# A change to a kernel

A Trainium2 kernel in Tile. Each change is traced through the code before it is run; then its result is given, and at the end why.

## The inputs

From the reference program:

~~~python
D_MODEL = 1024
BATCH = 1
SEQ = 2048
DEPTH = 1
DEC_BATCH = 8
DEC_SEQ = 8
PAST_LEN = 4096
PAGE_SIZE = 128
HEAD_DIM = 64
ATT_HEADS = (D_MODEL // 2) // HEAD_DIM
ATT_KV_HEADS = ATT_HEADS // 4
ATT_GROUP = ATT_HEADS // ATT_KV_HEADS
WINDOW = 128
ATT_BLOCK = WINDOW
ROPE_THETA = 10000.0
GLA_HEADS = 4
GLA_DK = (D_MODEL // 4) // GLA_HEADS
GLA_DV = (D_MODEL // 2) // GLA_HEADS
GLA_RANK = 16
GLA_GATE_TEMP = 16.0
GLA_CHUNK = 16
D_FF = 4 * D_MODEL
ATT_WIDTH = ATT_HEADS * HEAD_DIM
KV_WIDTH = ATT_KV_HEADS * HEAD_DIM
GLA_KW = GLA_HEADS * GLA_DK
GLA_VW = GLA_HEADS * GLA_DV
MIX_WIDTH = ATT_WIDTH + GLA_VW
IN_WIDTH = ATT_WIDTH + 2 * KV_WIDTH + 2 * GLA_KW + 2 * GLA_VW + GLA_RANK
EPS = 1e-6
kernel_name = "hymba_swa_sink_gla_sandwich_step"
_drawn_inputs = setup_inputs
def setup_inputs(seed: int = 0) -> dict:
    key = jax.random.key(seed)
    ks = jax.random.split(key, 20)
    nrm = jax.random.normal
    f32 = jnp.float32
    return {
        "x_prompt": nrm(ks[0], (BATCH, SEQ, D_MODEL), f32),
        "x_sample": nrm(ks[1], (DEC_BATCH, DEC_SEQ, D_MODEL), f32),
        "cache_k": nrm(ks[2], (DEPTH, DEC_BATCH, WINDOW, ATT_KV_HEADS, HEAD_DIM), f32),
        "cache_v": nrm(ks[3], (DEPTH, DEC_BATCH, WINDOW, ATT_KV_HEADS, HEAD_DIM), f32),
        "state_gla": nrm(ks[4], (DEPTH, DEC_BATCH, GLA_HEADS, GLA_DK, GLA_DV), f32),
        "w_in": nrm(ks[5], (DEPTH, D_MODEL, IN_WIDTH), f32) * D_MODEL ** -0.5,
        "w_gk2": nrm(ks[6], (DEPTH, GLA_RANK, GLA_KW), f32) * GLA_RANK ** -0.5,
        "b_gk": 0.02 * nrm(ks[7], (DEPTH, GLA_KW), f32),
        "g_gla": 1.0 + 0.05 * nrm(ks[8], (DEPTH, GLA_DV), f32),
        "sinks": 0.5 * nrm(ks[9], (DEPTH, ATT_HEADS), f32),
        "w_out": nrm(ks[10], (DEPTH, MIX_WIDTH, D_MODEL), f32) * MIX_WIDTH ** -0.5,
        "g_mix_pre": 1.0 + 0.05 * nrm(ks[11], (DEPTH, D_MODEL), f32),
        "g_mix_post": 1.0 + 0.05 * nrm(ks[12], (DEPTH, D_MODEL), f32),
        "g_ffn_pre": 1.0 + 0.05 * nrm(ks[13], (DEPTH, D_MODEL), f32),
        "g_ffn_post": 1.0 + 0.05 * nrm(ks[14], (DEPTH, D_MODEL), f32),
        "w_up": nrm(ks[15], (DEPTH, D_MODEL, D_FF), f32) * D_MODEL ** -0.5,
        "w_down": nrm(ks[16], (DEPTH, D_FF, D_MODEL), f32) * D_FF ** -0.5,
    }
def setup_inputs(seed=0):
    import zlib
    import numpy as np
    out = dict(_drawn_inputs(seed))
    spreads = {}
    factors = {'b_gk': 6.329, 'sinks': 8.0}
    for name, (base, spread) in spreads.items():
        noise = np.random.default_rng([zlib.crc32(name.encode()), seed]).standard_normal(out[name].shape)
        drawn = base * np.exp(spread * noise) if base else spread * noise
        out[name] = jnp.asarray(drawn.astype(out[name].dtype))
    for name, factor in factors.items():
        out[name] = (out[name] * factor).astype(out[name].dtype)
    return out
~~~

## The kernel

This version passes the check below. Parts that the changes do not touch are left out, as marked.

~~~python
# ... lines 1 to 5 stand in the diff
import concourse.tile as tile
from concourse import mybir
from concourse.masks import make_identity
from concourse._compat import with_exitstack
F32 = mybir.dt.float32
F32R = mybir.dt.float32r
U8 = mybir.dt.uint8
# ... lines 13 to 15 left out
PSUM = bass.MemoryType.PSUM
DRAM = bass.MemoryType.DRAM
P = 128
D = 1024
KT = D // P
T = 2048
NB = T // P
DB, DT = 8, 8
NS = DB * DT
W = 128
HD = 64
# ... lines 27 to 30 left out
NTILE = NB + 1
A_W = 768
A_N = 384
# ... lines 34 to 36 left out
LEVELS = (1, 2, 4, 8, 16, 32, 64)
NL = len(LEVELS)
S_LEVELS = (4, 2, 1)
SL = len(S_LEVELS)
FC = 256
# ... lines 42 to 50 left out
G_EARLY, G_LATE = (3, 0), (1, 2)
A_FILL = ((11, 2, 0), (10, 0, 2), (10, 0, 0), (12, 1, 0))
A_LEAD, A_SPLIT, A_PL_FIRST = 14, (2, 1, 0, 0), ()
A_PLAN = [(name, (int(at[0]), at[1])) for name, at in dict(
    first="1B", hi1="3B", x1="1B", lo1="0A", x0="0C", rest="3A", lo0="3A", junk="2A", turn="1A", rstd="1A", vl="3B"
).items()]
G_FIRST = (0, 1)
G_NEXT = (NB, *range(2, NB))
# ... lines 59 to 64 stand in the diff
def _level_tables(n, seg, levels):
    p = np.arange(n)
    k, t = p[:, None], p[None, :]
    same = (k // seg) == (t // seg)
    cols, masks = [], []
    for b in levels:
        start = t // (2 * b) * (2 * b)
        right = (t % (2 * b)) >= b
        cols.append(np.where(right, (k >= start + b) & (k <= t), (k > t) & (k < start + b)))
        mask = ((k // (2 * b)) == (t // (2 * b))) & ((k % (2 * b)) < b)
        masks.append(mask[:, right[0]])
    cols.append(same & (k <= t))
# ... lines 77 to 92 left out
    _, suf, msk = _level_tables(P, P, LEVELS)
# ... lines 94 to 113 left out
def f32(ap):
    return ap.bitcast(F32)
class InOrder:
    def __init__(self, tc, engine):
        self.tc, self.engine, self.last = tc, engine, None
    def __getattr__(self, name):
        call = getattr(self.engine, name)
        def queued(*a, **k):
            ins = call(*a, **k)
            if self.last is not None:
                how = mybir.DependencyInfo(mybir.DependencyClass.NoSync, mybir.DependencyReason.DATA)
                self.tc.add_manual_dep(ins.ins, self.last, how, reason="in order")
# ... lines 126 to 129 left out
def hybrid_step_kernel(ctx: ExitStack, tc: tile.TileContext, I, O):
# ... lines 131 to 146 left out
    te, ac, dv = (InOrder(tc, engine) for engine in (nc.tensor, nc.scalar, nc.vector))
# ... lines 148 to 150 left out
        return ps.tile(shape, F32, tag=kind, name=name, bufs=1 if kind in "de" else 2)
# ... lines 152 to 156 left out
    cpool = ctx.enter_context(tc.tile_pool(name="cpool", bufs=1))
# ... lines 158 to 170 left out
    rstd_all = cpool.tile([P, NTILE], F32, name="rstd_all")
    def bcast(pool, src, n, name):
        t = pool.tile([P, n], F32, name=name)
        nc.sync.dma_start(t, src.partition_broadcast(P))
        return t
# ... lines 176 to 184 left out
    def split_copy(hi, lo, src, vector=nc.vector):
        nc.scalar.activation(hi, src, AF.Copy)
        vector.tensor_tensor(lo, src, f32(hi), op=ALU.subtract)
    def split_gained(wh, wl, raw, k):
        g = gcol[:, k : k + 1]
        ac.activation(wh, raw, AF.Copy, scale=g)
        dv.scalar_tensor_tensor(wl, raw, g, f32(wh), op0=ALU.mult, op1=ALU.subtract)
    def load_raw(stg, k, c0, n, name, tag="w_raw", bufs=2):
        raw = stg.tile([P, n], F32, tag=tag, name=f"{name}_raw{k}", bufs=bufs)
        nc.sync.dma_start(raw, w_in[k * P : (k + 1) * P, c0 : c0 + n])
        return raw
    def three(ps, lh, ll, rh, rl, first, last, engine=nc.tensor):
        engine.matmul(ps, lh, rh, start=first, stop=False)
        engine.matmul(ps, lh, rl, start=False, stop=False)
        engine.matmul(ps, ll, rh, start=False, stop=last)
    gcol = cpool.tile([P, KT], F32, name="gcol")
    with nc.allow_non_contiguous_dma(reason="a column of gains"):
        nc.sync.dma_start(gcol, I["g_mix_pre"][0].rearrange("(k p) -> p k", p=P))
    gw = {}
    def g_width(c):
        return G_AT[c + 1] - G_AT[c]
# ... lines 206 to 212 left out
    def split_gw(c, k, raw):
        hi, lo = (t[:, k, : g_width(c)] for t in gw[c][1:])
# ... lines 215 to 219 left out
        nc.gpsimd.tensor_tensor(lo, raw, f32(hi), op=ALU.subtract)
# ... lines 221 to 228 left out
    kp = open_pool("consts")
    sp = open_pool("a_s")
    sp.tile([P, 8], F32, name="a_edge")
    gxTs, ropes, xs_in, xTs, proj, qks, rots, heads, vals = {}, {}, {}, {}, {}, {}, {}, {}, {}
# ... lines 233 to 247 left out
        pt = bank([P, 4, P], kind, f"xT_{i}_{h}")
        for k in range(4):
            te.transpose(pt[:, k, :n], xs_in[i][:n, (h * 4 + k) * P : (h * 4 + k + 1) * P], ident[:n, :n])
        hi, lo = (t[:, kk, :n] for t in xTs[i])
# ... lines 252 to 272 left out
        cc = slice(c * A_N, (c + 1) * A_N)
# ... lines 274 to 281 left out
        ac.activation(out, src, AF.Copy, scale=rstd_all[: rows(i), i : i + 1])
    def take_first(i):
        n = rows(i)
        qks[i] = sp.tile([P, 10, HD], F32, tag="qk", name=f"qk_{i}", bufs=2)
# ... lines 286 to 304 left out
        rs = rstd_all[:n, i : i + 1]
        return lambda: dv.scalar_tensor_tensor(vl, vps, rs, f32(vh), op0=ALU.mult, op1=ALU.subtract)
    def rotate(i, engine=nc.gpsimd):
        n = rows(i)
        qk, rope = qks.pop(i), ropes.pop(i)
# ... lines 310 to 329 left out
    half_of = slice(HD), slice(HD, P)
    def heads_T(i):
# ... lines 332 to 363 left out
        def lo(r):
# ... lines 365 to 379 left out
    def unit(i, r, jj, mo):
        nkt = min(i + 1, 2)
        nk = nkt * P
        rr = half_of[r]
# ... lines 384 to 427 left out
        both, hi, lo = ([v[:, r, u] for v in vs] for u in (slice(2), 0, 1))
        both = [v.rearrange("p u d -> p (u d)") for v in both]
# ... lines 430 to 449 left out
    def sample_unit(c, r, cached, kcs, mo):
        yield
        qs, kns = heads[NB]
        rr = slice(r * HD, (r + 1) * HD)
# ... lines 454 to 462 left out
        for b4 in range(4):
            b = c * 4 + b4
            lq = qs[rr, b].rearrange("p j t -> p (j t)")
            o_ = slice(b4 * 32, b4 * 32 + 32)
# ... lines 467 to 479 left out
        ac.activation(s, s, AF.Exp, bias=neg, accum_out=den)
# ... lines 481 to 485 left out
        pt = bank([P, 2, P], "c", f"spt_{r}_{c}")
# ... lines 487 to 495 left out
        for b4 in range(4):
            o_ = slice(b4 * 32, b4 * 32 + 32)
# ... lines 498 to 511 left out
    gps, projected = {}, set()
    def projecting(i, xT, chunks, act=nc.scalar):
        n = rows(i)
        for c in chunks:
# ... lines 516 to 518 left out
            for k in range(KT):
                for u, (x, w) in enumerate(products):
                    te.matmul(
                        p_[:, : g_width(c)], x[:, k, :], w[:, k, : g_width(c)],
                        start=k + u == 0, stop=k == KT - 1 and u == len(products) - 1,
                    )
                    yield
            if i not in gps:
                gps[i] = gp_pool.tile([P, G_W], F32, tag="gp", name=f"gp_{i}", bufs=2)
# ... lines 528 to 538 stand in the diff
    def load_cache(name, c):
        t = sp.tile([P, 4, P], F32, tag=f"cache_{name}", name=f"c{name}_{c}", bufs=1)
        nc.sync.dma_start(t, I[f"cache_{name}"][0, c * 4 : c * 4 + 4].rearrange("b w h d -> w b (h d)"))
        return t
    def load_consts():
        raw = [gp_pool.tile([P, G_W], F32, tag="gp", name=f"c_raw{u}", bufs=2) for u in range(2)]
        nc.sync.dma_start(raw[0][:, :P], I["c_suf"])
        nc.sync.dma_start(raw[1][:, : I["c_rest"].shape[1]], I["c_rest"])
        suf = kp.tile([P, P], F32R, name="c_suf")
        nc.vector.tensor_copy(suf, raw[0][:, :P])
        at = [0]
        def part(n, shape, dtype):
            t = kp.tile([n, *shape], dtype, name=f"c_{at[0]}")
            w = int(np.prod(shape))
            src = raw[1][:n, at[0] : at[0] + w]
            nc.vector.tensor_copy(t.rearrange("p a b -> p (a b)") if len(shape) > 1 else t, src)
            at[0] += w
            return t
        msk = part(P, [NL, P // 2], U8)
        slev = part(NS, [(SL + 1) * NS], F32R)
        ssuf = part(NS, [NS], F32R)
        smsk = part(NS, [SL, NS // 2], U8)
        onehot = part(NS, [DB], F32)
        dmsk = kp.tile([P, P], U8, name="dmsk")
        nc.vector.tensor_copy(dmsk, ident)
# ... lines 564 to 570 stand in the diff
    sinkp = sp.tile([P, 2], F32, name="sinkp")
    def run(products, n=None):
        deque(products if n is None else islice(products, n), 0)
    def start():
# ... lines 575 to 579 left out
        def split(c, k):
            cc = slice(c * A_N, (c + 1) * A_N)
            split_gained(wh[:, k, cc], wl[:, k, cc], raws[c, k], k)
# ... lines 583 to 596 left out
        second = [project(i, 1, "b") for i in range(2)]
# ... lines 598 to 624 left out
        with nc.allow_non_contiguous_dma(reason="a few sinks"):
# ... lines 626 to 645 left out
        for left in heads_T(0).values():
# ... lines 647 to 649 left out
        te.matmul(pj, sel, sinkj, start=True, stop=True)
# ... lines 651 to 653 left out
        for _ in range(min(n, len(weights))):
# ... lines 655 to 658 left out
    early, late = (deque((c, k) for c in cs for k in range(KT)) for cs in (G_EARLY, G_LATE))
# ... lines 660 to 674 left out
    now, ahead, behind = next(queue), next(queue), iter(())
# ... lines 676 to 678 left out
    for i in range(NB):
# ... lines 680 to 691 left out
        if i == 4:
            wgk, suf, msk, slev, ssuf, smsk, dmsk, onehot, ggla = load_consts()
# ... lines 694 to 711 left out
        for u in range(4):
# ... lines 713 to 716 left out
            later = next(queue)
# ... lines 718 to 737 left out
            behind, now, ahead = now, ahead, later
    for left in todo.values():
# ... lines 740 to 742 left out
    for n in range(4):
        later = next(queue, None)
# ... lines 745 to 754 left out
        if later:
            next(later)
        run(fill, 13)
# ... lines 758 to 760 left out
        if ahead:
            next(ahead)
        next(now)
        behind, now, ahead = now, ahead, later
    next(behind)
    run(fill, 8)
    run(behind)
    store()
    run(fill)
    for name in "kv":
        win = O[f"{name}_win_sample"][0].rearrange("b w h d -> b w (h d)")
        nc.sync.dma_start(win[:, : W - DT], I[f"cache_{name}"][0][:, DT:].rearrange("b w h d -> b w (h d)"))
        nc.sync.dma_start(win[:, W - DT :], new_d[name].rearrange("(b t) d -> b t d", b=DB))
    sp.release()
    sp = open_pool("g_s")
# ... lines 776 to 793 stand in the diff
    x_first = x_place(G_NEXT[0])
    gp_s = sp.tile([P, G_W], F32, name="gp_s")
    s0_place = sp.tile([P, DB, P], F32, name="s0")
    s_dec = sp.tile([P, 2, SL + 1, NS], F32, name="s_dec")
    s_kd = sp.tile([NS, 256], F32, name="s_kd")
    s_xk = sp.tile([P, 2, SL, NS], F32, name="s_xk")
    s_xq = sp.tile([P, 2, SL, 2, NS // 2], F32, name="s_xq")
    s_qd = sp.tile([P, 2, 2, NS], F32, name="s_qd")
    s_at = sp.tile([NS, 4, NS], F32, name="s_at")
    s_oT = sp.tile([P, 4, NS], F32, name="s_oT")
    s_qk = sp.tile([P, 2, 2, NS], F32, name="s_qk")
    s_sg = sp.tile([NS, 512], F32, name="s_sg")
    s_kx = sp.tile([NS, 2, P], F32, name="s_kx")
    nc.vector.memset(s_kx[:32, 0, :], 1.0)
# ... lines 808 to 824 stand in the diff
        te.matmul(z[:n], gt[:17, :n], wgk, start=True, stop=True)
# ... lines 826 to 835 stand in the diff
        gr = gp[:n, 1024:1536]
        t = next(sgs) if n == P else s_sg
        nc.scalar.activation(t[:n], gr, AF.Abs)
        nc.scalar.activation(t[:n], t[:n], AF.Exp, scale=-1.0)
        nc.scalar.activation(t[:n], t[:n], AF.Ln, bias=1.0)
# ... lines 841 to 848 stand in the diff
        for g in range(2):
# ... lines 850 to 863 stand in the diff
        qr = halves(qk[:, :, 1, :], b)[1]
        for r in range(2):
            rr = slice(r * HD, (r + 1) * HD)
            nc.vector.tensor_tensor(
# ... lines 868 to 874 stand in the diff
            nc.scalar.activation(left, al, AF.Exp, scale=1.0 / 16)
        if 2 * b < P:
            nc.vector.tensor_tensor(al, al, br[..., b - 1 :].to_broadcast(list(al.shape)), op=ALU.add)
        nc.vector.tensor_tensor(br, br, bl[..., b - 1 :].to_broadcast(list(br.shape)), op=ALU.add)
    def put_level(at, gm, mk, b, n):
        dst = halves(at, b)[1]
        m = mk.rearrange("p (m b) -> p m b", b=b).unsqueeze(1).to_broadcast([n, 4, n // (2 * b), b])
        return nc.vector.copy_predicated(dst, m, gm.rearrange("p h (m b) -> p h m b", b=b))
    def put_diagonal(i, at, gp, n):
        pr = next(prs)
        nc.vector.scalar_tensor_tensor(pr[:n], gp[:n, 0:256], 0.125, gp[:n, 256:512], op0=ALU.mult, op1=ALU.mult)
        dg = sp.tile([P, 4], F32, tag="dg", name=f"dg_{i}", bufs=2)
        nc.vector.tensor_reduce(dg[:n], pr[:n].rearrange("p (h d) -> p h d", h=4), op=ALU.add, axis=AX.X)
        nc.vector.copy_predicated(
            at, dmsk[:n, :n].unsqueeze(1).to_broadcast([n, 4, n]), dg[:n].unsqueeze(2).to_broadcast([n, 4, n])
        )
    def finish_out(i, og_src, sg, n, kind):
# ... lines 892 to 895 left out
        rs = sp.tile([P, 4], F32, tag="ors", name=f"ors_{i}", bufs=2)
# ... lines 897 to 903 left out
        for _ in range(S_WAIT[1] if i == NB else 1):
            yield 44, True
        pt = bank([P, 4, P], kind, f"ogT_{i}")
        for h in range(4):
            te.transpose(pt[:, h, :n], og[:n, h, :], ident[:n, :n])
        if i == NB - 1:
            hi, lo = late_mix
# ... lines 911 to 916 left out
    def decayed(i, ahead=False):
        assert (i, 3) in projected
        parts = yield from decays(i, gps[i], P, ahead=ahead)
# ... lines 920 to 923 left out
        before, after = next(befores), next(afters)
        nc.vector.tensor_copy(before, tT)
        nc.gpsimd.memset(after, 0.0)
        pre[i] = *parts[1:], before, after
    def gla(i, gp, og=iter(())):
        assert {(i, 0), (i, 1)} <= projected
        lh, ll, before, after = pre.pop(i)
        next(og, None)
        qk = qk_T(i, gp, P)
        dec = next(decs)
        yield G_FILL[0] if i else 24, True
        deque(og, 0)
        kd = next(kds)
        e_ = bank([P, 256], "d", f"es_{i}")
        te.matmul(e_, suf, lh, start=True, stop=False)
# ... lines 939 to 945 stand in the diff
        with tc.issue_after(ex.ins):
# ... lines 947 to 959 stand in the diff
                yield G_GM, l0 < NL - 1
            gm = bank([P, 2, 4, P // 2], "c", f"gm_{i}_{l0}")
# ... lines 962 to 974 stand in the diff
                next(following, None)
            if l0 == NL - 1:
                ds = bank([P, 2, P], "d", f"ds_{i}")
                for h in range(4):
                    te.matmul(
                        ds[half_of[h % 2], h // 2], kd[:, h * HD : (h + 1) * HD], gv[:, h * P : (h + 1) * P],
                        start=True, stop=True,
                    )
            for l in range(l0, min(l0 + 2, NL)):
                if l == NL - 1:
                    for g in range(2):
                        hh = slice(2 * g, 2 * g + 2)
                        nc.scalar.activation(at[:HD, hh, HD:], gm[half_of[g], l - l0, hh], AF.Copy)
# ... lines 988 to 1019 stand in the diff
        state = I["state_gla"][0].rearrange("b (g h) k v -> g (h k) b v", g=2)
# ... lines 1021 to 1026 stand in the diff
        qk = qk_T(i, gp, NS, "b")
        yield
        e_ = bank([P, 2, (SL + 1) * NS], "b", "se")
        for g in range(2):
            te.matmul(e_[:, g], lh[:NS, g * P : (g + 1) * P], slev, start=True, stop=False)
            te.matmul(e_[:, g], ll[:NS, g * P : (g + 1) * P], slev, start=False, stop=True)
        nc.scalar.activation(s_dec.rearrange("p g l t -> p g (l t)"), e_, AF.Exp, scale=1.0 / 16)
        yield
        e_ = bank([P, 256], "b", "ses")
        te.matmul(e_[:NS], ssuf, lh[:NS], start=True, stop=False)
        te.matmul(e_[:NS], ssuf, ll[:NS], start=False, stop=True)
        nc.scalar.activation(s_kd, e_[:NS], AF.Exp, scale=1.0 / 16)
        nc.vector.tensor_tensor(s_kd, s_kd, gp[:NS, 256:512], op=ALU.mult)
        for l, b in enumerate(S_LEVELS):
            leveled(s_xk, s_xq, s_dec, qk, l, b, NS)
        for r in range(2):
            rr = slice(r * HD, (r + 1) * HD)
            nc.vector.tensor_tensor(s_qd[rr, :, r, :], qk[rr, :, 1, :], s_dec[rr, :, SL, :], op=ALU.mult)
        put_diagonal(i, s_at, gp, NS)
        yield
        gm = bank([P, SL, 4, NS // 2], "b", "sgm")
# ... lines 1048 to 1058 left out
        for g in range(2):
# ... lines 1060 to 1066 left out
            for b2 in range(DB // 2):
                for u in range(2):
                    hot = onehot[:, b2 * 2 + u : b2 * 2 + u + 1]
                    nc.vector.tensor_scalar(s_kx[:, u], s_kd[:, g * P : (g + 1) * P], hot, None, op0=ALU.mult)
                yield
                ds = bank([P, 2, P], "b", f"sds_{g}_{b2}")
                for u in range(2):
                    for r, rr in enumerate(half_of):
                        h = 2 * g + r
                        te.matmul(ds[rr, u], s_kx[:, u, rr], gv[:, h * P : (h + 1) * P], start=True, stop=True)
                dst = s0[:, b2 * 2 : b2 * 2 + 2, :]
                nc.vector.tensor_tensor(dst, dst, ds, op=ALU.add)
            nc.sync.dma_start(O["gla_sample"][0, :, 2 * g : 2 * g + 2].rearrange("b h k v -> (h k) b v"), s0)
# ... lines 1080 to 1083 left out
        yield
        ob = bank([P, 4, P], "b", "s_ob")
        for h in range(4):
# ... lines 1087 to 1101 stand in the diff
        p_, c = gw[G_ORDER[0]][0], G_ORDER[0]
        m = p_.tile([P, 3, KT, P], F32R, tag=f"w{c}{(B_ORDER.index(i) + 1) % 2}", name=f"mt_{i}")
        ks = KT // 2 if i == NB - 1 else KT
        nc.sync.dma_start(f32(m[:, 0, :ks, :n]), mix_d[i][:, :ks])
        yield
        if i == NB:
            split_copy(m[:, 1, :, :NS], m[:, 1, :, NS:], f32(m[:, 0, :, :NS]))
            mixes[i] = m[:, 1], None
            return
        split_copy(m[:, 1, :ks, :n], m[:, 2, :ks, :n], f32(m[:, 0, :ks, :n]))
        parts = [[m[:, u, k, :n] for k in range(ks)] for u in (1, 2)]
        if i == NB - 1:
            for t, late in zip(parts, late_mix):
                t.extend(late[:, h, :] for h in range(4))
        mixes[i] = parts
    def out_projecting(te, i, banks, kinds="aabb"):
        if i not in mixes:
            deque(load_mix(i), 0)
        mh, ml = mixes.pop(i)
        for c in range(2):
            p_ = next_bank(kinds, f"out_{i}_{c}")
            cc = slice(c * 512, (c + 1) * 512)
            for k in range(KT):
                if i == NB:
                    products = [(mh[:, k], w) for w in wo[k]]
                else:
                    products = (mh[k], wo[k][0]), (mh[k], wo[k][1]), (ml[k], wo[k][0])
                for u, (x, w) in enumerate(products):
                    te.matmul(p_, x, w[:, cc], start=k + u == 0, stop=k == KT - 1 and u == len(products) - 1)
                    yield
            banks.append(p_)
    def out_proj(i):
        banks = []
        for _ in out_projecting(nc.tensor, i, banks):
            pass
        return banks
    def load_wo(ks, c):
        parts = [gw[c][0].tile([P, 3, D], F32R, tag=f"w{c}{u}", name=f"wo{u}_{c}") for u in range(2)]
        if len(ks) == 2:
            late_mix.extend(t[:, 2, :512].rearrange("p (h t) -> p h t", h=4) for t in parts)
        for n, k in enumerate(ks):
            wo[k] = [t[:, n, :] for t in parts]
            raw = raws[k % 4]
            if k < 4:
                for r in range(2):
                    e0 = r * 256 + k * HD
# ... lines 1148 to 1154 stand in the diff
        for c in range(2):
            scalar.activation(
                junk[:n, c * 512 : (c + 1) * 512], banks[c][:n], AF.Square, accum_out=ssq[:n, c : c + 1]
            )
        vector.tensor_tensor(ssq[:n, 0:1], ssq[:n, 0:1], ssq[:n, 1:2], op=ALU.add)
        rsqrt_mean(edge, ssq[:n, 3:4], ssq[:n, 0:1], n, D, vector=vector)
    def products():
        xT = {G_NEXT[0]: load_T(G_NEXT[0], x_first)}
        for i, after in zip(G_NEXT, (*G_NEXT[1:], None)):
            if after is not None:
                xT[after] = load_T(after, x_place(after))
            loads, later = iter(()), iter(())
            for c, ks in zip(G_ORDER, WO_PARTS):
                for n, _ in enumerate(projecting(i, xT[i], (c,))):
# ... lines 1169 to 1171 left out
                if after is None:
                    if c == G_ORDER[0]:
                        deque(loads, 0)
                        raws.extend(x_place("raw", (P, D), F32))
                        raws.extend((s0_place.rearrange("p b v -> p (b v)"), gp_s[:, :D]))
                    elif c == G_ORDER[1]:
                        loads = chain(first_mixes(), load_wo(ks, c))
                    else:
                        later = chain(later, load_wo(ks, c))
        deque(loads, 0)
        deque(side, 0)
        pair, third = B_ORDER[:2], B_ORDER[2]
        pairs = [(mixes.pop(i), [next_bank("aabb", f"out_{i}_{c}") for c in range(2)]) for i in pair]
# ... lines 1185 to 1192 stand in the diff
                elif k == 7 and banks is pairs[0][1]:
                    deque(loading, 0)
                for c, p_ in enumerate(banks):
                    cc = slice(c * 512, (c + 1) * 512)
                    for u, (x, w) in enumerate(((mh[k], wo[k][0]), (mh[k], wo[k][1]), (ml[k], wo[k][0]))):
                        te.matmul(
                            p_, x, w[:, cc], start=k + u == 0, stop=k == KT - 1 and u == 2, skip_group_check=True
                        )
                        yield
        for i, banks in early:
            mean_square(i, banks, raws[0])
        loading = load_mix(B_ORDER[3])
        next(loading)
        banks = []
        early.append((third, banks))
        for n, _ in enumerate(out_projecting(te, third, banks, "cc")):
            if n == KT * 3:
# ... lines 1210 to 1215 stand in the diff
    gps[NB] = gp_s
    for i in range(NB):
        parts = [gla(i, gps[i], ogs_of.pop(i - 1, iter(())))]
        if i == 0:
            parts = [(n or (12, True) for n in decayed(i)), *parts]
        for n, free in chain.from_iterable(parts):
            deque(islice(fill, n // 2), 0)
            for _ in range(free):
# ... lines 1224 to 1229 stand in the diff
    kp.release()
    gp_pool.release()
    h_pools = {p: open_pool(f"h_{p}") for p in H_EARLY}
    hs_pool = open_pool("h_s")
    H = {}
    def h_place(sb, p):
        H[p] = [h_pools[p].tile([P, KT // 2, BT], F32R, tag=f"h{p}{u}", name=f"H{p}{u}_{sb}", bufs=1) for u in range(2)]
    def open_pools(to, names, label, side="left"):
        to.update({name: open_pool(f"{label}_{name}", side) for name in names})
    def close_pools(pools, names=None):
        for name in list(pools)[::-1] if names is None else names[::-1]:
            pools.pop(name).release()
    for p in H_EARLY:
        h_place(0, p)
    U, R = {}, {}
# ... lines 1245 to 1248 left out
    def t_place(half, shape, name):
        return U["t"].tile(shape, F32, tag=f"t{half}", name=name, bufs=1)
    def sums_place(sb, j):
        sums[sb, j] = U["st1"].tile([P, 7, KT // 2, P], F32, tag="st", name=f"ht_{sb}_{j}", bufs=1)
    sums = {}
    sums_place(0, 0)
    gpost, gpre = (t_place(u, [P, D], name) for u, name in enumerate(("gpost", "gpre")))
    for t, name in ((gpost, "g_mix_post"), (gpre, "g_ffn_pre")):
        nc.sync.dma_start(t, I[name][0].partition_broadcast(P))
    def load_x(i, sync=nc.sync):
        if i == B_ORDER[-1]:
            x = s_first[:, 4:6].rearrange("p a t -> p (a t)")
# ... lines 1261 to 1267 stand in the diff
    def residual(i, banks, scalar=nc.scalar, vector=nc.vector, tensor=nc.tensor, sync=nc.sync, kinds=None):
        n = rows(i)
        at, pair = B_ORDER.index(i), i in B_ORDER[-2:]
        x = res_x.pop(i, None) or load_x(i)[0]
        ssq = ends[at % 2]
        if i == B_ORDER[-1]:
            x1 = s_second[:, 4:6].rearrange("p a t -> p (a t)")
        else:
            x1 = hs_pool.tile([P, D], F32, tag=f"h{at % 2}", name=f"x1_{i}", bufs=1)
        if i == NB:
            banks = [folded(x1[:NS, c * 512 : (c + 1) * 512], p_) for c, p_ in enumerate(banks)]
            junk = x1[NS:]
        else:
            junk = x1
        if at > 1:
            mean_square(i, banks, junk, scalar, vector)
        rs = ssq[:, 3:5]
        yield
        for c in range(2):
            cc = slice(c * 512, (c + 1) * 512)
            vector.scalar_tensor_tensor(
# ... lines 1289 to 1300 stand in the diff
        if pair:
            sums[i] = t_place(0, [P, 2, BT], "ht_last") if second else s_second[:, 2:4]
            order = (1, 0) if second else (0, 1)
        elif i < NB and not second and i:
            sums_place(sb, j)
        for h in range(2):
            kk = slice(h * 4, h * 4 + 4)
            if kinds is None:
                pt = next_bank("cdce", f"xnT_{i}_{h}")
            else:
                pt = bank([P, 512], kinds[h], f"xnT_{i}_{h}")
            pt = pt.rearrange("p (k t) -> p k t", k=4)
            for k in range(4):
                tensor.transpose(pt[:, k, :n], x1[:n, (h * 4 + k) * P : (h * 4 + k + 1) * P], ident[:n, :n])
            if i == NB:
                split_copy(xsT[:, kk, :NS], xsT[:, kk, NS:], pt[:, :, :NS], vector)
                continue
            if pair:
                scalar.activation(sums[i][:, order[h]], pt.rearrange("p k t -> p (k t)"), AF.Copy)
# ... lines 1320 to 1352 left out
        for u, raw in enumerate(h_raws[p]):
# ... lines 1354 to 1357 left out
        for u, raw in enumerate(h_raws.pop(p)):
# ... lines 1359 to 1365 left out
            (hs_pool if other else U["raw"]).tile(
                [P, KT // 2, FC], F32, tag=f"{'h' if other else 'raw'}{c}", name=f"raw{c}_{g}", bufs=1
            )
            for c in range(2)
        ]
        for c, raw in enumerate(raws[g]):
# ... lines 1372 to 1374 left out
        vector.tensor_tensor(lo, src, f32(hi), op=ALU.subtract)
# ... lines 1376 to 1383 left out
    def sums_13(g):
        (a11, a21), (a12, a22) = quarters(g)
        sums[g] = t = U["t13"].tile([P, KT // 2, 2, P], F32, tag="t", name=f"t13_{g}", bufs=1)
        dv.tensor_tensor(t[:, :, 0], a21, a22, op=ALU.add)
        dv.tensor_tensor(t[:, :, 1], a11, a21, op=ALU.subtract)
    def sums_24(g):
        (a11, a21), (a12, a22) = quarters(g)
        t = sums[g]
        dv.tensor_tensor(t[:, :, 0], t[:, :, 0], a11, op=ALU.subtract)
        dv.tensor_tensor(t[:, :, 1], a12, t[:, :, 0], op=ALU.subtract)
    def split_sums(g, n):
        halves_[g, n] = parts = [
            U[f"s{n}{'hl'[u]}"].tile([P, KT // 2, 2, P], F32R, tag="s", name=f"s{n}{u}_{g}", bufs=1) for u in range(2)
        ]
        split_by(ac, dv, *parts, sums[g])
# ... lines 1399 to 1405 stand in the diff
            split_up(0, 1, nc.scalar, nc.vector)
            (a11, a21), (a12, a22) = quarters(0)
            halves_[0, 13] = [
# ... lines 1409 to 1411 left out
            nc.vector.tensor_tensor(a21, a11, a21, op=ALU.subtract)
            for n_, src in enumerate((a22, a21)):
                split_by(nc.scalar, nc.vector, *(t[:, :, n_] for t in halves_[0, 13]), src)
            nc.vector.tensor_tensor(a22, a22, a11, op=ALU.subtract)
            nc.vector.tensor_tensor(a12, a12, a22, op=ALU.subtract)
    res = residual(*early.pop(0), sync=sy)
    run(res, 5)
    if B_ORDER[-1] not in mixes:
        deque(load_mix(B_ORDER[-1]), 0)
    mh, ml = mixes.pop(B_ORDER[-1])
    last_banks = [next_bank("aabb", f"out_{B_ORDER[-1]}_{c}") for c in range(2)]
    for k in range(KT):
        for c in range(2):
            for u, (x, w) in enumerate(((mh[k], wo[k][0]), (mh[k], wo[k][1]), (ml[k], wo[k][0]))):
# ... lines 1426 to 1450 left out
    res = residual(B_ORDER[-1], last_banks, ac, dv, te, sy, "dc")
# ... lines 1452 to 1466 left out
        if (g, at) not in SUM_AT:
# ... lines 1468 to 1479 left out
    kept, later = [], []
    def up(g, before):
        sb, fc = divmod(g, NFC)
        s = U[f"st{g % 2}"].tile([P, 7, BT], F32, tag="st", name=f"st_{g}", bufs=1) if g > 1 else (s_first, s_second)[g]
        first, more = g == 0, g + 1 < NG
        X, Z, Y, V = (bank([P, BT], kind, f"u{kind}_{g}") for kind in ("ab"[first], "c", "ba"[first], "de"[g % 2]))
        sam = bank([P, BT], "b", f"sam_{fc}") if sb == 0 else None
        for p in UP_FIRST if g < 2 else UP_ORDER:
            if 0 < p < 8:
                out = {1: X, 2: X, 5: Z, 3: Z, 7: V, 4: V, 6: Y}[p]
                hi, lo = H[p]
# ... lines 1491 to 1500 left out
            if p == 1:
# ... lines 1502 to 1522 left out
                if g == NFC - 3:
                    pairs = load_pair()
# ... lines 1525 to 1580 left out
            elif p == 8 and sb == 0:
                both = U["sam"].tile([P, FC], F32, tag="sam", name=f"both_{fc}", bufs=1)
# ... lines 1583 to 1655 left out
        at = (n - wide - 1) % 5 if n >= wide else n % 4
# ... lines 1657 to 1700 left out
    one, two = slice(0, 512), slice(512, D)
# ... lines 1702 to 1706 left out
            x1s[i] = Dp["x1"].tile([P, D], F32, tag="x1", name=f"fx1_{i}", bufs=6)
# ... lines 1708 to 1712 left out
        rs = Dp["n"].tile([P, 1], F32, tag="frs", name=f"frs_{i}", bufs=2)
# ... lines 1714 to 1722 left out
        x1 = x1s.pop(i)
# ... lines 1724 to 1731 left out
        x1, fg, ssq = ending[i]
# ... lines 1733 to 1747 left out
        for i, at, home in ((a, 1, "fa"), (b, 6, "fb")):
# ... lines 1749 to 1865 left out
        for _ in range(1 + (sb == 1 and p == late)):
# ... lines 1867 to 1886 left out
def kernel(**inputs):
# ... lines 1888 to 1890 left out
    arrays, ins, outs = {}, {}, {}
# ... lines 1892 to 1894 left out
        ins[name] = nc.dram_tensor(f"in_{name}", a.shape, mybir.dt.from_np(a.dtype), kind="ExternalInput").ap()
    for name, shape in _OUTS:
        outs[name] = nc.dram_tensor(f"out_{name}", shape, F32, kind="ExternalOutput").ap()
# ... lines 1898 to 1901 left out
~~~

## The check

Each version is built for the chip and then run in the instruction-level simulator with its race detector on. The run must end, and the outputs must be finite and agree with the reference within bounds. A version can fail by a data race, a semaphore race, a deadlock, NaN or inf, wrong values, a read of memory that it has not written, or a refusal by the build. The simulator fills memory that was never written with NaN and refuses most reads of bytes that still belong to an earlier tile. Tile gives a tile its slot at its first write; tiles of one tag take their slots in the order in which the code first writes them, while other ready work may be reordered; a deadlock over slots is found when the kernel is built. The race detector takes semaphore waits and drains, with what follows from them, as order. Queue order serves between TensorE's matmuls and transposes, except in the row-tile case below; on another engine it does not order a compute instruction's write after an earlier compute instruction's read, whatever the distance. It also counts as data races, when nothing orders them, two engines on one PSUM bank and 32-partition quadrant, reads included; two matmuls from different row tiles of one tiling mode into one bank and quadrant; and two Pool instructions in which different Q7 cores both read or both write the same 16 partitions, the cores being counted from each operand's start partition. A wait on an engine's compute instruction covers its earlier compute instructions. Most reads of SBUF or PSUM bytes last written under another tensor's name are refused, padding included.

## Change 1, to the kernel above

~~~diff
--- before.py
+++ after.py
@@ -1,5 +1,5 @@
 from collections import deque
-from contextlib import ExitStack
+from contextlib import ExitStack, nullcontext
 from itertools import chain, cycle, islice
 import numpy as np
 import concourse.bass as bass
@@ -59,6 +59,7 @@
 G_ORDER = (3, 0, 1, 2)
 G_FILL, G_GM = (38, 14, 13), 9
 G_LAST = 32
+G_HELD = 5
 S_WAIT = (2, 3, 6)
 WO_PARTS = ((), (0, 1, 2), (3, 4, 5), (6, 7))
 B_ORDER = (*(j + b for j in range(4) for b in (0, 4)), NB, *(j + b for j in range(4) for b in (8, 12)))
@@ -528,11 +529,12 @@
             out = gps[i][:n, G_AT[c] : G_AT[c + 1]]
             if i == NB:
                 act.activation(out, p_[:NS, : g_width(c)], AF.Copy, scale=rstd_all[:n, i : i + 1])
-                second = (s_sg, s_dec[:NS].rearrange("p g l t -> p (g l t)"))[c % 2][:, : g_width(c)]
+                second = (
+                    s_sg, s_xk[:NS].rearrange("p g l t -> p (g l t)"),
+                    s_xq[:NS].rearrange("p g l r t -> p (g l r t)"), s_dec[:NS].rearrange("p g l t -> p (g l t)"),
+                )[c][:, : g_width(c)]
                 act.activation(second, p_[NS:, : g_width(c)], AF.Copy)
-                nc.vector.scalar_tensor_tensor(
-                    out, second, rstd_all[:n, i : i + 1], out, op0=ALU.mult, op1=ALU.add
-                )
+                seconds.append((out, second))
             else:
                 act.activation(out, p_[:, : g_width(c)], AF.Copy, scale=rstd_all[:n, i : i + 1])
             projected.add((i, c))
@@ -564,7 +566,9 @@
         wgk = kp.tile([17, 256], F32, name="wgk")
         nc.sync.dma_start(wgk[:16], I["w_gk2"][0])
         nc.sync.dma_start(wgk[16:17], I["b_gk"])
-        ggla = bcast(kp, I["g_gla"][0], P, "ggla")
+        ggla = kp.tile([P, P], F32, name="ggla")[:, :1]
+        with nc.allow_non_contiguous_dma(reason="a column of gains"):
+            nc.sync.dma_start(ggla, I["g_gla"][0].rearrange("(p a) -> p a", a=1))
         return wgk, suf, msk, slev, ssuf, smsk, dmsk, onehot, ggla
     amask = sp.tile([P, 2 * P], F32, name="amask")
     smask = sp.tile([P, 2, W + NS], F32, name="smask")
@@ -776,18 +780,20 @@
     sp.tile([P, 112], F32, name="g_edge")
     def places(name, shape, n=1, kind=F32):
         return cycle([sp.tile(shape, kind, name=f"{name}{u}") for u in range(n)])
-    S = [sp.tile([P, 2, 2 * P], F32, name=f"S{u}") for u in range(2)]
+    S = [sp.tile([P, 2, P], F32, name=f"S{u}") for u in range(2)]
     glrT = [sp.tile([32, P], F32, name=f"glrT{u}") for u in range(2)]
     AT = sp.tile([P, 4, P], F32, name="AT")
     kds = places("kd", [P, 256], 2)
     ogs, mos = places("og", [P, 4, P]), places("mo", [P, 4, P])
     XK = sp.tile([P, 2, NL, P], F32, name="XK")
-    XQ = sp.tile([P, 2, NL, 2, P // 2], F32, name="XQ")
+    XQ = sp.tile([P, NL, 2, 2, P // 2], F32, name="XQ")
     sgs, prs = places("sg", [P, 512]), places("pr", [P, 256])
-    qds = places("qd", [P, 2, P], 2)
-    decs = places("dec", [P, 2, NL + 1, P])
+    qds = places("qd", [P, 2, 2, P])
+    decs = places("dec", [P, NL + 1, 2, P])
     befores, afters = places("before", [P, 2, P]), places("after", [P, 2, P])
-    qks = places("qk", [P, 2, 2, P], 2)
+    gks = places("gk", [P, 2, P])
+    both = [sp.tile([P, 2, 2, P], F32, name=f"gqr{u}") for u in range(2)]
+    gqrs = cycle(both)
     zts, lhs, lls = places("zt", [P, 256], 2), places("lh", [P, 256], 2, F32R), places("ll", [P, 256], 2, F32R)
     def x_place(name, shape=(P, KT, P), kind=F32R):
         return [sp.tile(list(shape), kind, tag=f"gx{u}", name=f"gx{u}_{name}", bufs=2) for u in range(2)]
@@ -808,17 +814,25 @@
     for u in range(2):
         nc.vector.memset(glrT[u], 1.0)
         nc.vector.memset(S[u], 0.0)
+        nc.vector.memset(both[u], 0.0)
     nc.vector.memset(AT, 0.0)
-    nc.vector.memset(XQ, 0.0)
     nc.gpsimd.memset(XK, 0.0)
-    for t in (s_xk, s_xq, s_qd, s_at):
+    for t in (s_qd, s_at):
         nc.gpsimd.memset(t, 0.0)
+    def add_seconds():
+        with tc.issue_after(puts[0].ins):
+            for out, second in seconds:
+                nc.vector.scalar_tensor_tensor(
+                    out, second, rstd_all[:NS, NB : NB + 1], out, op0=ALU.mult, op1=ALU.add
+                )
+        for t in (s_xk, s_xq):
+            nc.gpsimd.memset(t, 0.0)
     def decays(i, gp, n, kind="d", ahead=False):
         assert {(i, c) for c in range(4)} <= projected or i < NB
         gt = glrT[i % 2] if i < NB else s_kx[:32, 0, :]
         pg = bank([P, P], "c" if ahead else kind, f"pg_{i}")
         te.transpose(pg[:16, :n], gp[:n, 1536:1552], ident[:n, :n])
-        nc.vector.tensor_copy(gt[:16, :n], pg[:16, :n])
+        turned[i] = nc.vector.tensor_copy(gt[:16, :n], pg[:16, :n])
         for _ in range(S_WAIT[0] if i == NB else 1):
             yield 8, True
         z = bank([P, 256], kind, f"z_{i}")
@@ -826,10 +840,11 @@
         t = next(zts)
         nc.scalar.activation(t[:n], z[:n], AF.Abs)
         nc.scalar.activation(t[:n], t[:n], AF.Exp, scale=-1.0)
-        nc.scalar.activation(t[:n], t[:n], AF.Ln, bias=1.0)
-        nc.vector.scalar_tensor_tensor(t[:n], z[:n], 0.0, t[:n], op0=ALU.min, op1=ALU.subtract)
+        ln = nc.scalar.activation(t[:n], t[:n], AF.Ln, bias=1.0)
+        stt = nc.vector.scalar_tensor_tensor(t[:n], z[:n], 0.0, t[:n], op0=ALU.min, op1=ALU.subtract)
         lh, ll = next(lhs), next(lls)
-        nc.vector.tensor_copy(lh[:n], t[:n])
+        logs[i] = ln, stt
+        nc.scalar.activation(lh[:n], t[:n], AF.Copy)
         nc.vector.tensor_tensor(ll[:n], t[:n], f32(lh[:n]), op=ALU.subtract)
         return t, lh, ll
     def gate(i, gp, n):
@@ -841,8 +856,6 @@
         nc.vector.scalar_tensor_tensor(t[:n], gr, 0.0, t[:n], op0=ALU.min, op1=ALU.subtract)
         nc.scalar.activation(t[:n], t[:n], AF.Exp)
         nc.gpsimd.tensor_tensor(t[:n], t[:n], gr, op=ALU.mult)
-        t4 = t[:n].rearrange("p (h d) -> p h d", h=4)
-        nc.gpsimd.tensor_tensor(t4, t4, ggla[:n].unsqueeze(1).to_broadcast([n, 4, P]), op=ALU.mult)
         return t
     def qk_T(i, gp, n, kind="d"):
         pt = bank([P, 2, 2, n], kind, f"gqk_{i}")
@@ -850,14 +863,31 @@
             for a in range(2):
                 src = gp[:n, (1 - a) * 256 + g * P : (1 - a) * 256 + (g + 1) * P]
                 te.transpose(pt[:, g, a, :], src, ident[:n, :n])
-        qk = next(qks) if n == P else s_qk
-        nc.vector.tensor_copy(qk[:, :, 0, :], pt[:, :, 0, :])
-        nc.scalar.activation(qk[:, :, 1, :], pt[:, :, 1, :], AF.Copy, scale=0.125)
-        return qk
+        if n < P:
+            nc.vector.tensor_copy(s_qk[:, :, 0, :], pt[:, :, 0, :])
+            nc.scalar.activation(s_qk[:, :, 1, :], pt[:, :, 1, :], AF.Copy, scale=0.125)
+            return s_qk
+        k, qr = next(gks), next(gqrs)
+        nc.vector.tensor_copy(k, pt[:, :, 0, :])
+        for r, rr in enumerate(half_of):
+            nc.scalar.activation(qr[rr, r], pt[rr, :, 1, :], AF.Copy, scale=0.125)
+        return k, qr
     def halves(t, b):
         v = t.rearrange("p g (m s b) -> p s g m b", s=2, b=b)
         return v[:, 0], v[:, 1]
     def leveled(xk, xq, dec, qk, l, b, n):
+        if n == P:
+            k, qr = qk
+            if xk is not None:
+                dl = halves(dec[:, l], b)[0]
+                nc.vector.tensor_tensor(halves(xk[:, :, l, :], b)[0], dl, halves(k, b)[0], op=ALU.mult)
+            qr = qr.rearrange("p r g t -> p r (g t)").rearrange("p r (m s b) -> p s r m b", s=2, b=b)[:, 1]
+            dr = dec[:, l].rearrange("p g t -> p (g t)").rearrange("p (m s b) -> p s m b", s=2, b=b)[:, 1]
+            nc.vector.tensor_tensor(
+                xq[:, l].rearrange("p r g t -> p r (g t)").rearrange("p r (m b) -> p r m b", b=b), qr,
+                dr.unsqueeze(1).to_broadcast(list(qr.shape)), op=ALU.mult,
+            )
+            return
         dl, dr = halves(dec[:, :, l, :], b)
         if xk is not None:
             nc.vector.tensor_tensor(halves(xk[:, :, l, :n], b)[0], dl, halves(qk[:, :, 0, :], b)[0], op=ALU.mult)
@@ -868,7 +898,7 @@
                 xq[rr, :, l, r, : n // 2].rearrange("p g (m b) -> p g m b", b=b), dr[rr], qr[rr], op=ALU.mult
             )
     def level_sums(before, after, dec, l, b):
-        left, right = halves(dec[:, :, l, :], b)
+        left, right = halves(dec[:, l], b)
         (bl, br), al = halves(before, b), halves(after, b)[0]
         nc.scalar.activation(right, br, AF.Exp, scale=1.0 / 16)
         if l:
@@ -939,7 +969,7 @@
         te.matmul(e_, suf, ll, start=False, stop=True)
         ex = nc.scalar.activation(kd, e_, AF.Exp, scale=1.0 / 16)
         nc.gpsimd.tensor_tensor(kd, kd, gp[:, 256:512], op=ALU.mult)
-        ahead = (i + 1, 3) in projected
+        ahead = (i + 1, 3) in projected and i < NB - 4
         following = decayed(i + 1, ahead) if i < NB - 1 else iter(())
         if ahead:
             next(following, None)
@@ -947,13 +977,21 @@
             sg = gate(i, gp, P)
         at = AT
         put_diagonal(i, at, gp, P)
+        held = i in (0, NB - 1)
+        qd = next(qds)
+        def last_levels():
+            for l in range(G_HELD, NL):
+                leveled(XK, XQ, dec, qk, l, LEVELS[l], P)
+            nc.vector.tensor_tensor(qd, qk[1], dec[:, NL].unsqueeze(1).to_broadcast([P, 2, 2, P]), op=ALU.mult)
         for l, b in enumerate(LEVELS):
             level_sums(before, after, dec, l, b)
-            leveled(XK if l else None, XQ, dec, qk, l, b, P)
+            if l < G_HELD:
+                leveled(XK if l else None, XQ, dec, qk, l, b, P)
         yield G_FILL[1] if i < NB - 1 else G_LAST, 2
-        nc.scalar.activation(dec[:, :, NL, :], before, AF.Exp, scale=1.0 / 16)
-        qd = next(qds)
-        nc.vector.tensor_tensor(qd, qk[:, :, 1, :], dec[:, :, NL, :], op=ALU.mult)
+        nc.scalar.activation(dec[:, NL], before, AF.Exp, scale=1.0 / 16)
+        if not held:
+            with tc.issue_after(turned[i + 1].ins) if ahead else nullcontext():
+                last_levels()
         gv = gp[:, 512:1024]
         for l0 in range(0, NL, 2):
             if l0:
@@ -962,13 +1000,13 @@
             for l in range(l0, min(l0 + 2, NL)):
                 for g in range(2):
                     hh = slice(2 * g, 2 * g + 2)
-                    keys = XK[:, g, l, :] if l else qk[:, g, 0, :]
+                    keys = XK[:, g, l, :] if l else qk[0][:, g, :]
                     if l == NL - 1:
-                        te.matmul(gm[half_of[g], l - l0, hh], keys[:, :HD], XQ[:, g, l], start=True, stop=True)
+                        te.matmul(gm[half_of[g], l - l0, hh], keys[:, :HD], XQ[:, l, :, g], start=True, stop=True)
                         continue
                     for u, uu in enumerate(half_of):
                         te.matmul(
-                            gm[uu, l - l0, hh, u * 32 : u * 32 + 32], keys[:, uu], XQ[:, g, l, :, u * 32 : u * 32 + 32],
+                            gm[uu, l - l0, hh, u * 32 : u * 32 + 32], keys[:, uu], XQ[:, l, :, g, u * 32 : u * 32 + 32],
                             start=True, stop=True,
                         )
             if not (ahead and l0 == 2):
@@ -988,32 +1026,29 @@
                     continue
                 for u, uu in enumerate(half_of):
                     put = put_level(at[uu, :, uu], gm[uu, l - l0, :, u * 32 : u * 32 + 32], msk[uu, l, u * 32 : u * 32 + 32], LEVELS[l], HD)
+            if held and l0 == 0:
+                puts[i] = put
+                with tc.issue_after(put.ins):
+                    last_levels()
         So, Sn = S[i % 2], S[(i + 1) % 2]
         for g in range(2):
-            for r in range(2):
-                rr, cc = slice(r * HD, (r + 1) * HD), slice(r * P, (r + 1) * P)
-                nc.vector.scalar_tensor_tensor(
-                    Sn[rr, g, cc], So[rr, g, cc], dec[rr, g, NL, P - 1 : P], ds[rr, g],
-                    op0=ALU.mult, op1=ALU.add,
-                )
-        puts[0] = put
+            nc.vector.scalar_tensor_tensor(
+                Sn[:, g], So[:, g], dec[:, NL, g, P - 1 : P], ds[:, g], op0=ALU.mult, op1=ALU.add
+            )
+        puts["last"] = put
         yield G_FILL[2], 2
         o_ = bank([P, 4, P], "e", f"o_{i}")
-        for g in range(2):
-            hh = slice(2 * g, 2 * g + 2)
+        for h in range(4):
             if i > 0:
-                te.matmul(o_[:, hh].rearrange("p r v -> p (r v)"), qd[:, g, :], So[:, g, :], start=True, stop=False)
-            for h in (2 * g, 2 * g + 1):
-                te.matmul(
-                    o_[:, h, :], at[:, h, :], gv[:, h * P : (h + 1) * P], start=i == 0, stop=i == 0 or h % 2 == 1
-                )
+                te.matmul(o_[:, h, :], qd[:, h % 2, h // 2], So[:, h // 2], start=True, stop=False)
+            te.matmul(o_[:, h, :], at[:, h, :], gv[:, h * P : (h + 1) * P], start=i == 0, stop=True)
         ogs_of[i] = og = finish_out(i, lambda h: o_[:, h, :], sg, P, "e")
         if i == NB - 1:
             yield from og
             for g in range(2):
                 for r in range(2):
                     nc.sync.dma_start(
-                        O["gla_prompt"][0, 0, 2 * g + r], Sn[r * HD : (r + 1) * HD, g, r * P : (r + 1) * P]
+                        O["gla_prompt"][0, 0, 2 * g + r], Sn[r * HD : (r + 1) * HD, g]
                     )
     def gla_sample(gp):
         i = NB
@@ -1021,6 +1056,7 @@
         s0 = s0_place
         nc.sync.dma_start(s0, state[0])
         gv = gp[:NS, 512:1024]
+        yield
         _, lh, ll = yield from decays(i, gp, NS, "b")
         sg = gate(i, gp, NS)
         yield
@@ -1087,15 +1123,17 @@
             te.transpose(ob[:NS, h, :], s_oT[:, h, :], ident)
         yield from finish_out(i, lambda h: ob[:NS, h, :], sg, NS, "b")
     def first_mixes():
+        ln, lh = logs[NB - 1]
         for i in B_ORDER[:2]:
-            deque(load_mix(i), 0)
+            with tc.issue_after(ln.ins), tc.issue_after(lh.ins):
+                deque(load_mix(i), 0)
             yield
     def load_mix(i, lo=None, hi=None):
         n = rows(i)
         if lo is not None:
             nc.sync.dma_start(f32(lo), mix_d[i])
             yield
-            with tc.issue_after(puts[0].ins):
+            with tc.issue_after(puts["last"].ins):
                 split_copy(hi, lo, f32(lo))
             mixes[i] = [[t[:, k, :] for k in range(KT)] for t in (hi, lo)]
             return
@@ -1148,7 +1186,12 @@
                     nc.sync.dma_start(raw[r * HD : (r + 1) * HD], w_out[e0 : e0 + HD, :])
             else:
                 nc.sync.dma_start(raw, w_out[k * P : (k + 1) * P, :])
-            split_copy(*wo[k], raw)
+            if k < 4:
+                split_copy(*wo[k], raw)
+            else:
+                hi, lo = wo[k]
+                nc.scalar.activation(hi, raw, AF.Copy, scale=ggla)
+                nc.vector.scalar_tensor_tensor(lo, raw, ggla, f32(hi), op0=ALU.mult, op1=ALU.subtract)
             yield
     def mean_square(i, banks, junk, scalar=nc.scalar, vector=nc.vector):
         n, ssq = rows(i), ends[B_ORDER.index(i) % 2]
@@ -1185,8 +1228,11 @@
         early.extend((i, banks) for i, (_, banks) in zip(pair, pairs))
         for k in range(KT):
             for (mh, ml), banks in pairs:
-                if k < 5 and banks is pairs[0][1]:
+                if k < 4 and banks is pairs[0][1]:
                     next(later)
+                elif k == 4 and banks is pairs[0][1]:
+                    with tc.issue_after(puts[NB - 1].ins):
+                        next(later)
                 elif k == 5 and banks is pairs[0][1]:
                     loading = load_mix(third, *x_place("mt"))
                     next(loading)
@@ -1210,6 +1256,7 @@
                 deque(loading, 0)
             yield
     wo, pre, ogs_of, mixes, raws, late_mix, puts = {}, {}, {}, {}, [], [], {}
+    turned, logs, seconds = {}, {}, []
     early = []
     fill = products()
     side = iter(())
@@ -1224,6 +1271,7 @@
                 next(side, None)
             deque(islice(fill, n - n // 2), 0)
         if i == 0:
+            add_seconds()
             side = gla_sample(gp_s[:NS])
     deque(fill, 0)
     sp.release()
@@ -1261,7 +1309,7 @@
             return x, sync.dma_start(x, x_rows(i))
         x = R["x"].tile([P, D], F32, tag="x", name=f"bx_{i}", bufs=2)
         return x, sync.dma_start(x[: rows(i)], x_rows(i))
-    res_x = {}
+    res_x, steps = {}, {}
     for i in B_ORDER[:2]:
         res_x[i], loaded = load_x(i)
     sy = InOrder(tc, nc.sync)
@@ -1289,12 +1337,12 @@
                 x1[:n, cc], banks[c][:n], rs[:n, 0:1], gpost[:n, cc], op0=ALU.mult, op1=ALU.mult
             )
         yield
-        vector.tensor_tensor(x[:n], x1[:n], x[:n], op=ALU.add)
+        steps[i] = [vector.tensor_tensor(x[:n], x1[:n], x[:n], op=ALU.add)]
         sync.dma_start(x1_d[i], x[:n])
         scalar.activation(x1[:n], x[:n], AF.Square, accum_out=ssq[:n, 2:3])
         rsqrt_mean(edge, rs[:n, 1:2], ssq[:n, 2:3], n, D, vector=vector)
         yield
-        vector.scalar_tensor_tensor(x1[:n], x[:n], rs[:n, 1:2], gpre[:n], op0=ALU.mult, op1=ALU.mult)
+        steps[i].append(vector.scalar_tensor_tensor(x1[:n], x[:n], rs[:n, 1:2], gpre[:n], op0=ALU.mult, op1=ALU.mult))
         yield
         sb, j, second = i // 8, i % 4, i % 8 >= 4
         q = slice(j * P, (j + 1) * P)
@@ -1399,7 +1447,13 @@
     run(residual(*early.pop(0), kinds="de"))
     for n, i in enumerate(B_ORDER[3:-1], 1):
         early.append((i, out_proj(i)))
-        run(residual(*early.pop(0), kinds="de" if n == 1 else None))
+        res = residual(*early.pop(0), kinds="de" if n == 1 else None)
+        if n == 1:
+            next(res)
+            for step in steps[B_ORDER[0]]:
+                with tc.issue_after(step.ins):
+                    next(res)
+        run(res)
         if n == len(B_ORDER) - 5:
             load_up(0)
             split_up(0, 0, nc.scalar, nc.vector)
~~~

### Trace

1. The hunks, in order.
- Imports `nullcontext`; adds `G_HELD = 5`.
- `projecting`, sample tile: `second` per chunk in `s_sg`, `s_xk`, `s_xq`, `s_dec`; the add is deferred into `seconds`.
- `ggla` becomes a [P,1] column.
- `S` shrinks to [P,2,P]; `XQ`, `decs` put the level first; `qds` becomes one [P,2,2,P]; `qks` becomes `gks` and `both`.
- Memsets: `both` added, `XQ` removed, `s_xk`/`s_xq` moved into `add_seconds`.
- `decays`: records `turned`, `logs`; the `lh` copy moves to ScalarE.
- `gate` drops the gain; `load_wo` applies it for k >= 4.
- `qk_T`, `leveled`, `level_sums`: new layouts.
- `gla`: `ahead` limited, `last_levels` placed by `held`, new `gm` operands, state update, `o_` matmuls, state store.
- `gla_sample`: one more `yield`.
- `issue_after` edges in `first_mixes`, `load_mix`, `products`, `residual`; `steps`.

2. Does each `second` fit? The row lengths are `s_sg` 512, `s_xk` 2·3·64 = 384, `s_xq` 2·3·2·32 = 384, `s_dec` 2·4·64 = 512. The GLA columns are 0..1552, so the four widths sum to 1552. Before the change every width was at most 512. `G_AT` is left out, so widths 1 and 2 cannot be compared with 384. The capacities total 1792, enough for a split with both at 384 or less.

3. Who writes these bytes first, and who overwrites them? The ScalarE copy from `p_[NS:]` writes partitions 0..63 under each tile's name. `add_seconds` reads exactly that slice. It runs after tile 0, and `side = gla_sample(...)` is created after it, so `gate`'s `s_sg` write and the `s_dec` activation are traced later and wait on the read. The GpSimd memsets of `s_xk` and `s_xq` follow the adds, clearing all 128 partitions before `leveled` fills its halves; Tile places the Vector-read to Pool-write wait. Both inputs and the pointer scalar start at partition 0.

4. Are all four sample chunks traced by `add_seconds`? `G_NEXT` starts with NB. Fill steps for i=0: 8 in `decays`, 24, `G_FILL[1]` 14, three `G_GM` of 9, `G_FILL[2]` 13, and the `None` yields at 12 each. The printed numbers give 86 before those. The sample products list is left out; `load_mix` shows the sample pattern of two products per k, so 4·8·2 = 64. With three products 96 would be needed. The passing `assert {(i, c) for c in range(4)} <= projected or i < NB` runs at the first `side` step of i=1. The count supports completion inside i=0.

5. `both` and `XQ`. `both[u]` is [p, r, g, t], zeroed once. `qr[rr, r]` writes only rows of half r in slot r, shape [64,2,128] matching `pt[rr, :, 1, :]`; the other rows stay zero on every trip. In `leveled`, `(g t)` = 256 splits as (m s b); t = 128 is a multiple of 2b, so g folds into m. The right halves give [p,2,128/b,b], and `xq[:, l]` with (g t) = 128 gives the same shape. Every byte of `XQ[:, l]` is written before its matmul, which closes the removed memset. `XQ[:, l, :, g]` is [p, r, 64], so output column block r is head 2g+r. The zero times `dec` product needs finite `dec` right halves: `level_sums` writes `right` on all partitions for every l. Level 0 reads `qk[0]` and never the left half.

6. One `gk` place instead of two. `k` of tile i is read by `leveled` and the level-0 matmuls, all traced inside `gla(i)`; `qk_T(i+1)` overwrites afterwards with a tracked wait. `qd` likewise is read by the `o_` matmuls within `gla(i)`. `finish_out` reads only `o_` and `sg`.

7. Is `last_levels` traced before its readers? `level_sums` runs for all seven levels first, and `dec[:, NL]` is written before either call. For i=1..14 the call precedes the `gm` loop. For i=0 and 15 it sits after the puts of l0=0; levels 5 and 6 are read at l0=4 and l0=6, `qd` at the end. Levels 0..4 are done in the first loop. The diff indentation puts `if held and l0 == 0` at the l0 level, so it runs once.

8. Keys. `turned[i+1]`: with `ahead`, `next(following, None)` reaches the first yield of `decays`, after the copy. `puts[0]` and `puts[15]` are set at l0=0; `puts["last"]` after every tile. `logs[15]` is set in `gla(14)`: `ahead` is false (14 < 12 fails) and `following` advances at l0=0, 2, 4, with the logs filled at the second step. `first_mixes` runs while tile 15's chunk 1 projects, which precedes `gla(15)`. Whether that falls after l0=2 of `gla(14)`, and whether `k == 4` falls after l0=0 of `gla(15)`, depends on fill counts in left-out lines. A miss would be a KeyError at build.

9. Can the edges form a cycle? Each goes from a later-traced instruction to an earlier-traced one on the same engine. Slots by tag matter: for i > 0, `turned[i+1]` needs a "c" bank whose earlier holders are tile i-1's `gm`, released by puts and, for the last level, by ScalarE copies into `at`, that need nothing from tile i. `residual` n=1 waits on steps of `B_ORDER[0]`, fully traced by `run(residual(...))` before it; `steps[0]` holds two entries, matching two further yields. No back edge appears.

10. State. `ds[half, h//2]` holds head h's [64,128] block; `Sn[:, g]` rows of half r are head 2g+r. The scalar `dec[:, NL, g, 127:128]` is per (r, dk) row. One instruction over 128 partitions equals the two old halves. The store `Sn[rr, g]` is [64,128].

11. `o_` flags, one bank of 4·128 fp32. For i>0, head h: `start=True` clears the bank's bits, `qd[:, h%2, h//2]` (zero outside half h%2) times `So[:, h//2]` is written, then `at` accumulates and stops. The Trainium skill, PSUM — Partial Sum Buffer, states that `first_mm` clears bits, not data, and that matmuls complete in program order. Each group closes before the next opens, so finished heads keep their data. For i=0 each matmul is start and stop. All contract over 128 rows.

12. The gain. `g_gla` is per dv, and `og` was multiplied by `sg`. Rows k·128+p of `w_out` for k=4..7 are GLA head k-4, dv = p, so scaling row p by `ggla[p]` is the same product, for the sample too, since `gate` drops it for both. The scale form matches `split_gained` with fp32 operands at partition 0. The DMA writes column 0, the only one read.

13. `lh` on ScalarE is an F32R output of a Copy activation from SBUF, read back by Vector with a tracked wait. In `qk_T` Vector and ScalarE share bank `pt`; Tile serializes such pairs within one tensor.

14. Space per partition in bytes: `S` 4096 to 2048, `qds` 2048 to 2048, `qks` 4096 to `gks` 1024 plus `both` 4096. Net -1024; `ggla` unchanged.

15. Weighing. No printed line shows a fault. The open points are build-time ones: widths in step 2 and key timing in step 8. The riskiest new access is `XQ` without its memset, closed by the full-width `tensor_tensor` into `xq[:, l]` from the zeroed `both`. The forecast is a pass.

Verdict before the run: it passes the check (chance of passing: 76 in 100).

### Result

The version passed the check. It also gave the right result on a Trainium2 chip.

## Why change 1 passed

A near version failed with a data race:

~~~text
PsumBankConflict: PSUM bank conflict (core 0): PE WRITE(o_1_5578) and the earlier PE WRITE(o_1_5578) both use PSUM bank 5, partitions 0-31, and nothing orders them: the earlier instruction is PE instruction #2349 and engine PE is only synchronized with PE instructions through #2325. PSUM collision: two Tensor Engine matmuls from different row tiles (stationary operands at SBUF partitions 0 and 64, tiling mode 64x128) write the same PSUM bank quadrant (partitions 0-127 and 0-127) without ordering. The PE array runs different row tiles of one tiling mode concurrently; on trn2 this is NRT error 1004 (PSUM_COLLISION) at 4 or more fp32 columns per matmul and silently wrong sums at 1-2 columns.
[cut]
~~~

From that version to this one (the hunks that bear on the fault; 3 others are left out):

~~~diff
--- before.py
+++ after.py
@@ -789,8 +789,8 @@
     XQ = sp.tile([P, NL, 2, 2, P // 2], F32, name="XQ")
     sgs, prs = places("sg", [P, 512]), places("pr", [P, 256])
-    qds = places("qd", [P, 2, P], 2)
+    qds = places("qd", [P, 2, 2, P])
     decs = places("dec", [P, NL + 1, 2, P])
     befores, afters = places("before", [P, 2, P]), places("after", [P, 2, P])
-    gks, gqs = places("gk", [P, 2, P]), places("gq", [P, 2, P])
+    gks = places("gk", [P, 2, P])
     both = [sp.tile([P, 2, 2, P], F32, name=f"gqr{u}") for u in range(2)]
     gqrs = cycle(both)
@@ -985,5 +983,5 @@
             for l in range(G_HELD, NL):
                 leveled(XK, XQ, dec, qk, l, LEVELS[l], P)
-            nc.vector.tensor_tensor(qd, qk[1], dec[:, NL], op=ALU.mult)
+            nc.vector.tensor_tensor(qd, qk[1], dec[:, NL].unsqueeze(1).to_broadcast([P, 2, 2, P]), op=ALU.mult)
         for l, b in enumerate(LEVELS):
             level_sums(before, after, dec, l, b)
@@ -1042,7 +1040,6 @@
         o_ = bank([P, 4, P], "e", f"o_{i}")
         for h in range(4):
-            g, rr = h // 2, half_of[h % 2]
             if i > 0:
-                te.matmul(o_[:, h, :], qd[rr, g, :], So[rr, g, :], start=True, stop=False)
+                te.matmul(o_[:, h, :], qd[:, h % 2, h // 2], So[:, h // 2], start=True, stop=False)
             te.matmul(o_[:, h, :], at[:, h, :], gv[:, h * P : (h + 1) * P], start=i == 0, stop=True)
         ogs_of[i] = og = finish_out(i, lambda h: o_[:, h, :], sg, P, "e")
~~~

The change shrinks `S` to `[P, 2, P]`, so heads 2g and 2g+1 share the columns of `So[:, g]` on partitions 0-63 and 64-127. The `o_` matmul must select one half, and all four heads write one bank: 4·128 fp32 = 2 KiB.

The near version selected by slicing: `qd[rr, g, :]` against `So[rr, g, :]`. For i > 0 the stationary operand starts at partition 0 for even h and 64 for odd h, 64 rows deep. The message names this: `o_1`, tiling mode 64x128, stationary operands at partitions 0 and 64, bank 5, unordered. The pair is likely an even and an odd head of tile 1, the first tile with that matmul.

The rule comes from the message and from the Trainium skill, PSUM — Partial Sum Buffer, which agree: different row tiles of one tiling mode may not write one bank and quadrant at once, and queue order from `InOrder` does not separate them.

This version selects by zeros. `nc.vector.memset(both[u], 0.0)` and `qr[rr, r]` leave slot r zero outside half r. The broadcast product with `dec[:, NL]` carries that into `qd`. So `te.matmul(o_[:, h, :], qd[:, h % 2, h // 2], So[:, h // 2], ...)` contracts over 128 rows from partition 0: one row tile, where queue order serves.

The trace in hindsight. Step 11 decided it with "All contract over 128 rows" and the zero padding of `qd`, but it argued from the written-bits and never named the row-tile rule. Step 15 ranked the removed `XQ` memset riskiest instead of the `o_` bank.

Step 4 is false in "`load_mix` shows the sample pattern of two products per k": the two-product list is printed in `out_projecting`, not `load_mix`, and `projecting`'s list is left out. Its count of 86 is right: 8+24+14+27+13. Step 4 is also false for this version in saying that the assert "runs at the first `side` step of i=1": the `yield` added to `gla_sample` before `decays` ends that step, so the assert runs at the second one.

Steps 2, 4 and 8 rested on left-out lines. The pass settles them: widths fit, all sample chunks were added, and every key existed at build.

To carry over. When a layout change packs two heads on partition halves and their matmuls write one PSUM bank and quadrant, check each stationary operand's start partition and row count: 64-row slices at 0 and 64 are different row tiles and, in one tiling mode with nothing ordering them, collide, while a zero-padded 128-row operand stays in one tile.
